# A change to a kernel

A Trainium2 kernel in raw Bass. Each change is traced through the code before it is run; then its result is given, and at the end why.

## The inputs

From the reference program:

~~~python
D_MODEL = 1024
BATCH = 1
SEQ = 512
DEPTH = 1
GRID_W = 64
CTX_LEN = 256
RET_HEADS = 4
RET_DK = D_MODEL // RET_HEADS
RET_DV = 2 * D_MODEL // RET_HEADS
RET_CHUNK = 128
DIFF_DH = 64
DIFF_HEADS = D_MODEL // (2 * DIFF_DH)
DIFF_DV = 2 * DIFF_DH
Q_BLOCK = 128
N_EXPERTS = 32
TOP_K = 4
D_FF = D_MODEL
SWIGLU_LIMIT = 7.0
SWIGLU_ALPHA = 1.702
MOE_BLOCK = 128
ROPE_BASE = 10000.0
EPS = 1e-6
RET_QK_W = RET_HEADS * RET_DK
RET_V_W = RET_HEADS * RET_DV
DIFF_QK_W = DIFF_HEADS * 2 * DIFF_DH
DIFF_V_W = DIFF_HEADS * DIFF_DV
IN_SPLITS = (RET_QK_W, RET_QK_W, RET_V_W, RET_V_W, DIFF_QK_W, DIFF_QK_W, DIFF_V_W, D_MODEL, D_MODEL)
IN_COLS = sum(IN_SPLITS)
kernel_name = "hybrid_retention_diffattn_moe_dit_block"
_drawn_inputs = setup_inputs
def setup_inputs(seed: int = 0) -> dict:
    key = jax.random.key(seed)
    ks = jax.random.split(key, 32)
    f32 = jnp.float32
    nrm = lambda k, shape, s: jax.random.normal(k, shape, f32) * s
    decay_base = jnp.asarray(np.log(2.0 ** (5 + np.arange(RET_HEADS)) - 1.0), f32)
    return {
        "x": nrm(ks[0], (BATCH, SEQ, D_MODEL), 1.0),
        "c": nrm(ks[1], (BATCH, D_MODEL), 1.0),
        "ctx": nrm(ks[2], (BATCH, CTX_LEN, D_MODEL), 1.0),
        "c_ctx": nrm(ks[3], (D_MODEL,), 1.0),
        "norm1_g": 1.0 + nrm(ks[4], (DEPTH, D_MODEL), 0.1),
        "norm2_g": 1.0 + nrm(ks[5], (DEPTH, D_MODEL), 0.1),
        "w_mod": nrm(ks[6], (DEPTH, D_MODEL, 6 * D_MODEL), 0.5 * D_MODEL ** -0.5),
        "b_mod": nrm(ks[7], (DEPTH, 6 * D_MODEL), 0.02),
        "w_in": nrm(ks[8], (DEPTH, D_MODEL, IN_COLS), D_MODEL ** -0.5),
        "ret_decay_logit": decay_base[None, None, :] + nrm(ks[9], (DEPTH, 2, RET_HEADS), 0.1),
        "ret_norm_g": 1.0 + nrm(ks[10], (DEPTH, RET_HEADS, RET_DV), 0.1),
        "diff_q_norm_g": 1.0 + nrm(ks[11], (DEPTH, DIFF_DH), 0.1),
        "diff_k_norm_g": 1.0 + nrm(ks[12], (DEPTH, DIFF_DH), 0.1),
        "diff_lambda": nrm(ks[13], (DEPTH, 4, DIFF_DH), 0.1),
        "diff_norm_g": 1.0 + nrm(ks[14], (DEPTH, DIFF_DV), 0.1),
        "w_br_ret": nrm(ks[15], (DEPTH, RET_V_W, D_MODEL), RET_V_W ** -0.5),
        "w_br_diff": nrm(ks[16], (DEPTH, DIFF_V_W, D_MODEL), DIFF_V_W ** -0.5),
        "w_out": nrm(ks[17], (DEPTH, D_MODEL, D_MODEL), D_MODEL ** -0.5),
        "router_w": nrm(ks[18], (DEPTH, D_MODEL, N_EXPERTS), D_MODEL ** -0.5),
        "router_b": nrm(ks[19], (DEPTH, N_EXPERTS), 0.01),
        "exp_w1": nrm(ks[20], (DEPTH, N_EXPERTS, D_MODEL, 2 * D_FF), D_MODEL ** -0.5),
        "exp_b1": nrm(ks[21], (DEPTH, N_EXPERTS, 2 * D_FF), 0.02),
        "exp_w2": nrm(ks[22], (DEPTH, N_EXPERTS, D_FF, D_MODEL), D_FF ** -0.5),
        "exp_b2": nrm(ks[23], (DEPTH, N_EXPERTS, D_MODEL), 0.02),
    }
def setup_inputs(seed=0):
    import zlib
    import numpy as np
    out = dict(_drawn_inputs(seed))
    spreads = {}
    factors = {'ret_norm_g': 3.147,
     'diff_q_norm_g': 5.822,
     'diff_k_norm_g': 6.012,
     'diff_lambda': 8.0,
     'diff_norm_g': 2.776,
     'router_b': 4.099,
     'exp_b1': 8.0,
     'exp_b2': 8.0}
    for name, (base, spread) in spreads.items():
        noise = np.random.default_rng([zlib.crc32(name.encode()), seed]).standard_normal(out[name].shape)
        drawn = base * np.exp(spread * noise) if base else spread * noise
        out[name] = __import__('jax').numpy.asarray(drawn.astype(out[name].dtype))
    for name, factor in factors.items():
        out[name] = (out[name] * factor).astype(out[name].dtype)
    return out
~~~

## The kernel

This version passes the check below. Parts that the changes do not touch are left out, as marked.

~~~python
import math
from contextlib import ExitStack
import concourse.bass as bass
from concourse import mybir
F32 = mybir.dt.float32
F32R = mybir.dt.float32r
BF16 = mybir.dt.bfloat16
I32 = mybir.dt.int32
U32 = mybir.dt.uint32
ALU = mybir.AluOpType
ACT = mybir.ActivationFunctionType
AX = mybir.AxisListType
P = 128
D = 1024
KC = D // P
L = 512
# ... lines 17 to 21 left out
COL = 512
KH = 4
NRAW = 2
RSLOTS = 4
# ... lines 26 to 32 stand in the diff
GRID_W = 64
GRID_H = L // GRID_W
DH = 64
# ... lines 36 to 44 left out
MAX_BLOCKS = L * TOP_K // P - 1 + N_EXPERTS
# ... lines 46 to 58 left out
V_AT, FILL_AT, BR_AT, NEXT_AT = ((K_AT[0] + d, K_AT[1] + d) for d in (2, 4, 6, 8))
OUT0 = DIFF0 + 24
def head_at(h):
# ... lines 62 to 67 stand in the diff
WIN = 2 * L - P
C_ROPE_R = C_WIN + WIN
C_ROPE_D = C_ROPE_R + 2 * GRID_H + 2 * GRID_W
# ... lines 71 to 76 left out
N_CONST = C_EYE3 + N_EXPERTS
A_WORDS = 17920
A_XT, A_X, A_SQ, A_MOD, A_BMOD = 0, 6144, 12288, 13824, 15872
# ... lines 80 to 87 left out
A_GFB, A_GAB, A_A2B, A_SH2B = 8192, 9216, 10240, 11264
# ... lines 89 to 95 left out
A_XG, A_Y, A_GS, A_TH, A_AC = 0, 1024, 2048, 3072, 9216
MOD_A = 2 * D // COL
# ... lines 98 to 117 left out
TURN0 = 6 * COL
HEAD0 = TURN0 + T
TURN_CUTS = ((COL, T), (0, COL))
def at(i, per, k):
    return i * per + k
def chunk(i, j):
    return j if isinstance(i, int) and i == 0 else i * MOE_N - (MOE_N - FIRST) + j
def rounds(i, j):
    first = (j if isinstance(i, int) and i == 0 else j - (MOE_N - FIRST)) % ERAW
    before = (first < MOD_SLOTS) + (first + MOD_SLOTS < MOD_N) + (first in OUT_RAW[::3])
    if isinstance(i, int) and i == 0:
        return before + j // ERAW
    return i * (MOE_N // ERAW) + before + (j - (MOE_N - FIRST)) // ERAW
def act_bank(i, hf):
    return 6 + hf if isinstance(i, int) and i == 0 else hf
def raw_slot(i, j):
    return j % ERAW if isinstance(i, int) and i == 0 else (j - (MOE_N - FIRST)) % ERAW
class Steps:
    def __init__(self, eng, sem, base=0):
        self.eng, self.sem, self.base, self.k = eng, sem, base, 0
# ... lines 138 to 142 left out
def extra_blocks(eng, n_items, item):
    some = N_EXPERTS + 3
    with eng.Fori(N_EXPERTS, some) as i:
        with eng.If(i < n_items):
            item(i)
    with eng.If(some < n_items):
        with eng.Fori(some, MAX_BLOCKS) as i:
            with eng.If(i < n_items):
                item(i)
def build(nc, a, scratch):
    mod_d, h2_d, list_d, acc_d, accr_d = scratch
    ctx = ExitStack()
    with ctx:
        def sb(name, shape, dt=F32):
            return ctx.enter_context(nc.sbuf_tensor(name, shape, dt))
        def sem(name):
            return ctx.enter_context(nc.semaphore(name))
        cst = sb("cst", [P, N_CONST])
        raw = sb("raw", [P, RSLOTS, KH, COL])
        whi = sb("whi", [P, NSPL, KH, COL], F32R)
        wlo = sb("wlo", [P, NSPL, KH, COL], F32R)
        hhi = sb("hhi", [P, KC, T], F32R)
# ... lines 165 to 171 stand in the diff
        ones = sb("ones", [P, 16])
        ss = sb("ss", [P, 16])
        sm = sb("sm", [P, 16])
        rs = sb("rs", [P, 16])
        rs2 = sb("rs2", [P, 8])
        half = sb("half", [P, 16])
        hsc = sb("hsc", [P, RET_HEADS, 8])
        hs = sb("hs", [P, 8])
        gqk = sb("gqk", [P, 2, DH])
        dng = sb("dng", [P, 1])
        lam = sb("lam", [P, 8])
        low_rows = sb("low_rows", [P, 1])
        nmx = sb("nmx", [P, 2, 2])
        den = sb("den", [P, 2, 2])
        rd = sb("rd", [P, 2, HG, 2])
        ratio = sb("ratio", [P, 2, 1])
        small = sb("small", [P, 32])
        def F(off, *shape):
            n = 1
            for s in shape:
                n *= s
            v = ar[:, off:off + n]
            if len(shape) == 1:
                return v
            names = "abc"[:len(shape)]
            return v.rearrange("p (%s) -> p %s" % (" ".join(names), " ".join(names)),
                               **{names[k]: shape[k] for k in range(len(shape) - 1)})
        ps = ctx.enter_context(nc.psum_tensor("ps", [P, 8, 512], F32))
        psf = ps[:, :, :].rearrange("p b n -> p (b n)")
        ident = cst[:, C_ID:C_ID + P]
        s_const = sem("s_const")
        s_cvec = sem("s_cvec")
# ... lines 204 to 215 left out
        e_hi = sem("e_hi")
        e_lo = sem("e_lo")
# ... lines 218 to 226 stand in the diff
        x_normed = sem("x_normed")
        x_turned = sem("x_turned")
# ... lines 229 to 320 left out
        pool_m = sem("pool_m")
# ... lines 322 to 328 left out
        cur_ready = sem("cur_ready")
# ... lines 330 to 340 left out
        act_hi = sem("act_hi")
        act_lo = sem("act_lo")
        y_out = sem("y_out")
# ... lines 344 to 349 stand in the diff
        gate_buf = [F(A_TMP, 2, COL)[:, c % 2, :] for c in range(KC)] + [F(A_OY + c % 7 * COL, COL) for c in range(KC)]
        hh = [h[:, :, :].rearrange("p a b -> p (a b)").rearrange("p (s k n) -> p s k n", s=3, k=KH) for h in (hhi, hlo)]
        bias = [hh[0][:, 2, q, :] for q in range(2)]
        sel = hh[0][:, 2, 2, 0:P]
        out_w = [[w[:, 0:KC, L:T], v[:, 0], v[:, 1], w[:, 0:KH, 0:L]] for w, v in ((hhi, whi), (hlo, wlo))]
        mod_slot = [raw[:, 1, :, :], raw[:, 2, :, :], raw[:, 3, :, :], F(A_MOD, KH, COL)]
        crow = F(A_XT, P)[0:2 * KC, :]
        piece = raw[:, 2, :, :].rearrange("p k n -> p (k n)").rearrange("p (a n) -> p a n", a=2)
        piece_acc, piece_b = (raw[:, 3, 2 * k:2 * k + 2, :].rearrange("p k n -> p (k n)") for k in range(2))
        e_raw = [raw[:, k, :, :] for k in range(RSLOTS)] + [F(A_EW + k * KH * COL, KH, COL) for k in range(2)]
        flat = lambda v: v.rearrange("p k n -> p (k n)")
        e_raw = [flat(v) for v in e_raw]
        e_whi = [flat(v) for v in (whi[:, 0, :, :], whi[:, 1, :, :], hh[0][:, 0], hh[0][:, 1])]
        e_wlo = [flat(v) for v in (wlo[:, 0, :, :], wlo[:, 1, :, :], hh[1][:, 0], hh[1][:, 1])]
        mhi = [yhi[:, c, :] if c < KH else hhi[:, c, 0:L] for c in range(KC)]
        mlo = [ylo[:, c, :] if c < KH else hlo[:, c, 0:L] for c in range(KC)]
        items_i = sb("items_i", [1, 2 * ITEMS], I32)
# ... lines 367 to 372 stand in the diff
        lgx = F(A_GAP + 4 * DH + 2 * N_EXPERTS + 32, 8)
        rt = [A_RT]
# ... lines 375 to 393 left out
        lrow = R(LT * TOP_K).bitcast(I32)
        lval = R(LT * TOP_K, 2).bitcast(I32)
        listsb = R(4 * N_EXPERTS, 2).bitcast(I32)
# ... lines 397 to 399 left out
        slots_i = F(A_SLOTS + P, P).bitcast(I32)
# ... lines 401 to 419 left out
        def _(sp):
# ... lines 421 to 435 left out
            for k, v in enumerate((a["c"].rearrange("o (k p) -> (o k) p", p=P), a["c_ctx"].rearrange("(k p) -> k p", p=P))):
                sp.dma_start(crow[k * KC:(k + 1) * KC, :], v).then_inc(s_cvec, 16)
            sp.dma_start(cst[:, C_ID:C_ID + P], a["consts"][:, C_ID:C_ID + P]).then_inc(s_cvec, 16)
            def load_mod(j):
                if j >= MOD_SLOTS:
                    sp.wait_ge(mod_used, j - MOD_SLOTS + 1)
                sp.dma_start(mod_slot[j % MOD_SLOTS], rows(w_mod, (j % 2) * KH * P, MOD_COLS[j // 2] * COL)).then_inc(
# ... lines 443 to 502 left out
            def load_out(k):
# ... lines 504 to 507 left out
                sp.dma_start(raw[:, OUT_RAW[k], :, :], rows(a["w_out"], kh * KH * P, c * COL)).then_inc(
# ... lines 509 to 525 left out
            sp.dma_start(F(A_GFB, D), mod_d[0:1, 5 * D:6 * D].broadcast_to((P, D))).then_inc(vec2, 16)
            for r in range(4):
                sp.dma_start(F(A_BSRC, D)[32 * r:32 * r + 32, :], a["exp_b1"][:, r // 2 * D:(r // 2 + 1) * D]).then_inc(b_loaded, 16)
            def one(e):
                return slice(e, e + 1) if isinstance(e, int) else bass.ds(e, 1)
            def load_w1(e, i, j):
# ... lines 532 to 534 left out
                elif not isinstance(i, int) or j >= ERAW:
                    sp.wait_ge(e_lo, chunk(i, j) - ERAW + 1)
                sp.dma_start(e_raw[raw_slot(i, j)], a["exp_w1"][one(e), j * P:(j + 1) * P, :].rearrange(
                    "o p n -> p (o n)")).then_inc(e_loaded[raw_slot(i, j)], 16)
            def load_w2(e, i, j, k):
                sp.wait_ge(e_lo, chunk(i, j) - ERAW + 1)
# ... lines 541 to 558 left out
            for j in range(ERAW, FIRST):
                load_w1(0, 0, j)
            with sp.Fori(1, N_EXPERTS) as i:
                for j in range(FIRST):
                    load_w1(i, i, j)
                for k in range(MOE_N - FIRST):
                    load_w2(i - 1, i, FIRST + k, k)
            sp.wait_ge(items_ready, 1)
            n_items = sp.value_load(count_i[0:1, 0:1], min_val=N_EXPERTS, max_val=MAX_BLOCKS)
            def extra(i):
                e = sp.value_load(items_i[0:1, bass.ds(i + ITEMS, 1)], min_val=0, max_val=N_EXPERTS - 1)
                e0 = sp.value_load(items_i[0:1, bass.ds(i + ITEMS - 1, 1)], min_val=0, max_val=N_EXPERTS - 1)
                for j in range(FIRST):
                    load_w1(e, i, j)
                for k in range(MOE_N - FIRST):
                    load_w2(e0, i, FIRST + k, k)
            extra_blocks(sp, n_items, extra)
            end = sp.value_load(count_i[0:1, 1:2], min_val=N_EXPERTS - 1, max_val=MAX_BLOCKS - 1)
# ... lines 577 to 583 stand in the diff
            st = Steps(pool, pool_pre)
            pool.dma_start(lgx[:, :], a["ret_decay_logit"].rearrange("o n -> o n").broadcast_to((P, 8))).then_inc(s_small, 16)
            pool.dma_start(lamt[:, :, :].rearrange("p a b -> p (a b)"),
                           a["diff_lambda"].broadcast_to((P, 4 * DH))).then_inc(s_small, 16)
# ... lines 588 to 594 stand in the diff
            st.did(pool.memset(linit[:, :, :], 0))
            st.did(pool.memset(cur[:, :], 0))
            st.wait()
            st.did(pool.iota(linit[:, :, 0:1], [[0, N_EXPERTS]], base=L, channel_multiplier=1))
            st.wait()
            def more_inputs():
                pool.dma_start(cst[:, P:N_CONST], a["consts"][:, P:N_CONST]).then_inc(s_const, 16)
# ... lines 602 to 611 left out
            def hold():
                pool.sem_inc(pool_tick, 1)
            def rstd(src, n, mean, st, out=None, m0=0):
                hold()
# ... lines 616 to 632 left out
            with pool.Fori(0, GROUPS) as g:
                for t in range(LT + TT):
# ... lines 635 to 637 left out
                    hold()
# ... lines 639 to 660 left out
            eye3 = cst[:, C_EYE3:C_EYE3 + N_EXPERTS]
            def list_tile(t):
                pool.wait_ge(route_ready, t + 1)
                for n in range(t * TOP_K, (t + 1) * TOP_K):
                    pool.indirect_dma_start(list_d, bass.IndirectOffsetOnAxis(ap=lrow[:, n:n + 1], axis=0),
                                            lval[:, n, :], None).then_inc(listed, 16)
            def gather(rows):
                pool.indirect_dma_start(F(A_XG, D), None, h2_d,
                                        bass.IndirectOffsetOnAxis(ap=rows, axis=0),
                                        bounds_check=L - 1, oob_is_err=False).then_inc(gathered, 16)
            firsti = first[:, :, :].bitcast(I32)
            for t in range(LT - 1):
                row_rstd(t)
            list_tile(0)
            row_rstd(LT - 1)
            pool.tensor_copy(sel, eye3[:, 0:1].broadcast_to((P, P))).then_inc(sel_ready, 1)
            list_tile(1)
            pool.wait_ge(first_ready, 1)
# ... lines 679 to 682 left out
            pool.tensor_copy(cur[:, :], firsti[:, 0, :]).then_inc(cur_ready, 1)
# ... lines 684 to 691 left out
            n_items = pool.value_load(count_i[0:1, 0:1], min_val=N_EXPERTS, max_val=MAX_BLOCKS)
            def next_sel(i, e1):
                pool.wait_ge(sel_used, i + 1)
                hold()
                pool.tensor_copy(sel, cst[:, bass.ds(e1 + C_EYE3, 1)].broadcast_to((P, P))).then_inc(sel_ready, 1)
            def next_gather(i, code2):
                pool.wait_ge(xt_turned, i * 2 + 4)
                pool.wait_ge(gathered, i * 16 + 32)
                hold()
                pool.tensor_copy(nxt[:, :], listsb[:, bass.ds(code2, 1), :].rearrange(
                    "p o w -> p (o w)")).then_inc(pool_m, 1)
                pool.wait_ge(pool_m, i + 1)
                hold()
                gather(nxt[:, 0:1])
            def scatter(i):
                pool.wait_ge(y_out, i + 1)
                hold()
                pool.indirect_dma_start(a["out"], bass.IndirectOffsetOnAxis(ap=cur[:, 0:1], axis=0),
                                        F(A_Y, D), None, bounds_check=L - 1, oob_is_err=False,
                                        compute_op=ALU.add).then_inc(y_added, 16)
                pool.wait_ge(y_added, i * 16)
                hold()
            def item(i):
                code = pool.value_load(items_i[0:1, bass.ds(i, 1)], min_val=0, max_val=4 * N_EXPERTS - 1)
                e1 = pool.value_load(items_i[0:1, bass.ds(i + ITEMS + 1, 1)], min_val=0, max_val=N_EXPERTS - 1)
                code2 = pool.value_load(items_i[0:1, bass.ds(i + 2, 1)], min_val=0, max_val=4 * N_EXPERTS - 1)
# ... lines 718 to 720 left out
                pool.tensor_copy(cur[:, :], listsb[:, bass.ds(code, 1), :].rearrange(
                    "p o w -> p (o w)")).then_inc(cur_ready, 1)
            next_sel(0, 1)
            pool.wait_ge(stored, 16 * LT)
            for t in range(LT):
                pool.wait_ge(gb_out, 2 * t + 2)
                hold()
                pool.indirect_dma_start(a["out"], bass.IndirectOffsetOnAxis(ap=lval[:, t * TOP_K, 0:1], axis=0),
                                        bias_rows[t], None, bounds_check=L - 1, oob_is_err=False,
                                        compute_op=ALU.add).then_inc(acc_init, 16)
            next_gather(0, 2)
            pool.wait_ge(acc_init, 16 * LT)
# ... lines 733 to 745 stand in the diff
                s = j % NRAW
                if not (isinstance(i, int) and per * i + base + j - RET0 < NSPL):
# ... lines 748 to 757 stand in the diff
                if t:
                    act.wait_ge(x_sq, t)
                act.activation(F(A_SQ, D), F(A_X, TT, D)[:, t, :], ACT.Square,
                               accum_out=ss[:, t:t + 1]).then_inc(x_sq, 1)
            def x_keep(t):
                for q in range(2):
                    act.wait_ge(x_turned, 2 * t + q + 1)
                    act.activation(F(A_XT, KC, T)[:, 4 * q:4 * q + 4, t * P:(t + 1) * P],
                                   ps[:, 4 + 2 * (t % 2) + q, :].rearrange("p (c n) -> p c n", c=4),
                                   ACT.Copy).then_inc(x_kept, 1)
# ... lines 768 to 779 left out
            def h_high(k):
                xt = F(A_XT, KC, T)[:, k, :]
                act.activation(hhi[:, k, 0:L], xt[:, 0:L], ACT.Identity,
                               bias=mcols[:, 0, k:k + 1], scale=mcols[:, 1, k:k + 1])
                act.activation(hhi[:, k, L:T], xt[:, L:T], ACT.Identity,
                               bias=mcols[:, 2, k:k + 1], scale=mcols[:, 3, k:k + 1]).then_inc(h_hi, 1)
# ... lines 786 to 800 left out
            def decay(h):
                act.wait_ge(r_head, at(h, 3, 3))
                act.activation(F(A_DEC, 1536)[:, 0:WIN], F(A_DEC, 1536)[:, 0:WIN], ACT.Exp).then_inc(r_exp, 1)
                act.activation(F(A_DEC, 1536)[:, WIN:WIN + 640], cst[:, C_WIN + 256:C_WIN + WIN], ACT.Exp,
                               scale=hs[:, 0:1], bias=hs[:, 2:3]).then_inc(r_exp, 1)
                act.activation(F(A_TMP, 1024)[:, 0:640], cst[:, C_WIN + 256:C_WIN + WIN], ACT.Exp,
                               scale=hs[:, 1:2], bias=hs[:, 3:4]).then_inc(r_exp, 1)
            def raw_out(f):
                act.activation(rawqk[:, f, :], ps[:, QK_BANKS[f], :], ACT.Copy,
                               scale=DK ** -0.5 if f < 2 else 1.0).then_inc(qk_out, 1)
            def k_out(h):
                raw_out(2)
                raw_out(3)
                act.activation(F(A_KT, 2, T)[:, :, L:T], ps[:, extra_k_bank(h), :].rearrange("p (c n) -> p c n", c=2),
                               ACT.Copy).then_inc(qk_out, 1)
            def tile_out(n, bank):
                act.activation(rawt[:, n % TT, :], ps[:, bank, :], ACT.Copy).then_inc(q_raw, 1)
# ... lines 818 to 821 left out
            def gate_tanh(n):
# ... lines 823 to 829 left out
                act.activation(gate_buf[n], ps[:, bank, :], ACT.Tanh, scale=0.5).then_inc(gg_tanh, 1)
# ... lines 831 to 837 left out
            for h in range(RET_HEADS):
# ... lines 839 to 841 left out
                for t in range(TT):
                    tile_end(b, 8 * h, t, TT)
                    act.activation(F(A_V, TT, DV)[:, t, :], ps[:, V_BANKS[t], :], ACT.Copy).then_inc(v_out, 1)
                hi(*DIFF, b + 3)
                hi(*DIFF, b + 4)
                for t in range(LT):
                    tile_end(b + 2, 8 * h + 5, t, LT)
                    act.activation(F(A_GATE, LT, DV)[:, t, :], ps[:, G_BANKS[t], :], ACT.Tanh,
                                   scale=0.5).then_inc(g_tanh, 1)
# ... lines 851 to 864 left out
                for c in range(4):
                    act.activation(yhi[:, c, :], ps[:, (5 + c) % 8, :], ACT.Identity,
                                   scale=hs[:, 4 + c:5 + c]).then_inc(yt_hi, 1)
# ... lines 868 to 888 left out
            def merged_high(c):
# ... lines 890 to 894 left out
                act.activation(mhi[c], F(A_ACC, KC, L)[:, c, :], ACT.Copy, scale=0.5).then_inc(m_hi, 1)
            for g in range(GROUPS):
                b = K_AT[g]
                def turned_q(n):
# ... lines 899 to 901 left out
                    act.activation(dst, ps[:, TURN_BANKS[g][n % 2], :].rearrange("p (c n) -> p c n", c=HG),
                                   ACT.Copy).then_inc(q_out, 1)
# ... lines 904 to 909 left out
                def turned_out(u):
                    for hf, (k0, k1) in enumerate(TURN_CUTS):
                        act.wait_ge(at_turned, at(g, 2 * NU, 2 * u + hf + 1))
                        act.activation(F(A_AT, 2, T)[:, u % 2, k0:k1], psf[:, TURN0 + k0:TURN0 + k1],
                                       ACT.Copy).then_inc(at_out, 1)
                def head_out(u):
                    qt, c = u // HG, u % HG
                    act.wait_ge(ov_done, at(g, NU, u + 1))
                    act.activation(F(A_DQT, HG, L)[:, c, qt * P:(qt + 1) * P],
                                   psf[:, HEAD0:HEAD0 + P], ACT.Copy,
                                   scale=rd[:, qt % 2, c, 0:1]).then_inc(ob_out, 1)
                def y_high(c):
                    act.wait_ge(yd_turned, at(g, HG, c + 1))
                    act.activation(yhi[:, c, :], ps[:, 1 + c, :], ACT.Identity, scale=dng[:, 0:1]).then_inc(yd_hi, 1)
# ... lines 924 to 933 left out
                for n, t in enumerate(V_SEQ[g]):
                    tile_end(b + 2, DONE_V[g], n, TT)
                    act.activation(F(A_DV, TT, 512)[:, t, :], ps[:, K_BANKS[g][t], :],
                                   ACT.Copy).then_inc(dv_out, 1)
# ... lines 938 to 970 left out
            def out_high(k):
# ... lines 972 to 979 left out
                act.activation(out_w[0][k], out_raw(k), ACT.Copy).then_inc(hi_made, 1)
# ... lines 981 to 1000 left out
            def x_columns(t, q):
# ... lines 1002 to 1005 left out
                act.activation(F(A_H2T, 2, KC, P)[:, t % 2, 4 * q:4 * q + 4, :],
                               ps[:, n, :].rearrange("p (c n) -> p c n", c=4), ACT.Copy).then_inc(h2_out, 1)
            def hi_e(i, j):
                if isinstance(i, int) and i == 0 and j < ESPL:
                    act.wait_ge(tile_done, DONE_OUT + 2 * LT)
                else:
                    act.wait_ge(e_used, chunk(i, j) - ESPL + 1)
                s = raw_slot(i, j)
                act.wait_ge(e_loaded[s], rounds(i, j) * 16 + 16)
                act.activation(e_whi[j % ESPL], e_raw[s], ACT.Copy).then_inc(e_hi, 1)
            xthi = yhi[:, 0:2, :].rearrange("p a (k n) -> p (a k) n", n=P)
            acthi = ylo[:, 0:2, :].rearrange("p a (k n) -> p (a k) n", n=P)
            def x_high(n):
                for q in range(2):
                    act.wait_ge(xt_turned, n * 2 + q + 1)
                    act.activation(xthi[:, 4 * q:4 * q + 4, :], ps[:, q, :].rearrange("p (c n) -> p c n", c=4),
                                   ACT.Copy).then_inc(xt_hi, 1)
            def glu(i):
                act.wait_ge(e_used, chunk(i, FIRST - 1) + 1)
                act.activation(F(A_GS, D), psf[:, 2 * COL:4 * COL], ACT.Silu, scale=ALPHA).then_inc(glu_done, 1)
            def act_high(i):
                for hf in range(2):
                    act.wait_ge(act_turned, i * 2 + hf + 1)
                    act.activation(acthi[:, 4 * hf:4 * hf + 4, :], ps[:, act_bank(i, hf), :].rearrange("p (c n) -> p c n", c=4),
                                   ACT.Copy, scale=1.0 / ALPHA).then_inc(act_hi, 1)
            def item(i):
                for j in range(AHEAD, ESPL):
                    hi_e(i, j)
                if isinstance(i, int):
                    act.sem_inc(y_out, 1)
                act_high(i - 1)
                for j in range(ESPL, MOE_N - 1):
                    hi_e(i, j)
                glu(i)
                hi_e(i, MOE_N - 1)
                x_high(i + 1)
                for j in range(AHEAD):
# ... lines 1043 to 1053 left out
            x_columns(2, 1)
            gate_exp(2)
            x_columns(3, 0)
# ... lines 1057 to 1063 stand in the diff
            bsrc = F(A_BSRC, D)
            act.activation(bsrc[64:128, :], bsrc[64:128, :], ACT.Identity, bias=ones[64:128, 0:1]).then_inc(bias_hi, 1)
            act.wait_ge(bias_hi, 1)
            for q in range(2):
                act.activation(bias[q], bsrc[:, q * COL:(q + 1) * COL], ACT.Copy).then_inc(bias_hi, 1)
# ... lines 1069 to 1072 left out
            act.activation(b23[0:32, :], b2, ACT.Copy).then_inc(gb_hi, 1)
            act.activation(b23[64:96, :], b2, ACT.Copy).then_inc(gb_hi, 1)
            act.wait_ge(route_step, 5)
            act.activation(dense3[0:32, :], ps[0:N_EXPERTS, 7, :], ACT.Copy).then_inc(gb_hi, 1)
            act.activation(dense3[32:64, :], ps[0:N_EXPERTS, 7, :], ACT.Copy).then_inc(gb_hi, 1)
            def bias_out(t):
# ... lines 1079 to 1083 left out
                for c in range(2):
                    act.activation(bias_rows[t][:, c * COL:(c + 1) * COL], ps[:, 6 + c, :],
                                   ACT.Copy).then_inc(gb_out, 1)
            for j in range(ESPL, FIRST - 1):
                hi_e(0, j)
            bias_out(0)
            hi_e(0, FIRST - 1)
# ... lines 1091 to 1097 left out
            for j in range(LT - 2, AHEAD):
# ... lines 1099 to 1103 left out
            n_items = act.value_load(count_i[0:1, 0:1], min_val=N_EXPERTS, max_val=MAX_BLOCKS)
            extra_blocks(act, n_items, item)
            end = act.value_load(count_i[0:1, 1:2], min_val=N_EXPERTS - 1, max_val=MAX_BLOCKS - 1)
            act_high(end)
            for j in range(AHEAD, ESPL):
                hi_e(end + 1, j)
        @block.vector
        def _(dve):
# ... lines 1112 to 1118 left out
                                ALU.subtract).then_inc(lo_made, 1)
            def branch_ready(base, per, i, j, done, n, f):
                if f % 4 == 3:
# ... lines 1122 to 1133 stand in the diff
                dve.wait_ge(mod_used, 2 * n + 2)
                V.tensor_tensor(bm[0:2, c, :], ps[0:2, c, :], bm[0:2, c, :], ALU.add).then_inc(mod_rows, 1)
# ... lines 1136 to 1171 left out
            st.did(V.tensor_scalar(hsc[:, :, 2:3], lf, float(C), None, ALU.mult))
            st.did(V.tensor_scalar(hsc[:, :, 3:4], lb, float(L), None, ALU.mult))
# ... lines 1174 to 1176 left out
            def mod_columns(n):
                ks = slice(KH * n, KH * n + KH)
# ... lines 1179 to 1335 left out
            def norm_a(g, n):
# ... lines 1337 to 1347 left out
                if t < LT:
# ... lines 1349 to 1351 left out
                    halves = lambda v: v.rearrange("p (g s d) -> p g s d", s=2, d=16)
# ... lines 1353 to 1533 left out
            def scale_rows(t, c0=0, c1=2):
                cols = slice(c0 * COL, c1 * COL)
# ... lines 1536 to 1612 left out
            def lo_e(i, j):
                s = raw_slot(i, j)
                dve.wait_ge(e_hi, chunk(i, j) + 1)
                dve.wait_ge(e_loaded[s], rounds(i, j) * 16 + 16)
                V.tensor_tensor(e_wlo[j % ESPL], e_raw[s], e_whi[j % ESPL].bitcast(F32),
                                ALU.subtract).then_inc(e_lo, 1)
# ... lines 1619 to 1689 left out
            V.tensor_tensor(b2, b2, F(A_GFB, D)[0:N_EXPERTS, :], ALU.mult).then_inc(b2_scaled, 1)
            xthi = yhi[:, 0:2, :].rearrange("p a (k n) -> p (a k) n", n=P)
            xtlo = yhi[:, 2:4, :].rearrange("p a (k n) -> p (a k) n", n=P)
            acthi = ylo[:, 0:2, :].rearrange("p a (k n) -> p (a k) n", n=P)
            actlo = ylo[:, 2:4, :].rearrange("p a (k n) -> p (a k) n", n=P)
# ... lines 1695 to 1700 left out
            def activate(i, between):
                dve.wait_ge(e_used, chunk(i, FIRST - 1) + 1)
# ... lines 1703 to 1709 left out
            def act_low(i):
                for hf in range(2):
                    dve.wait_ge(act_hi, i * 2 + hf + 1)
                    V.scalar_tensor_tensor(out=actlo[:, 4 * hf:4 * hf + 4, :],
                                           in0=ps[:, act_bank(i, hf), :].rearrange("p (c n) -> p c n", c=4),
                                           scalar=1.0 / ALPHA,
                                           in1=acthi[:, 4 * hf:4 * hf + 4, :].bitcast(F32), op0=ALU.mult,
                                           op1=ALU.subtract).then_inc(act_lo, 1)
            def give_y(i, last):
                dve.wait_ge(cur_ready, i + 1)
                dve.wait_ge(e_used, last + 1)
                V.scalar_tensor_tensor(out=F(A_Y, D), in0=psf[:, 6 * COL:8 * COL], scalar=cur[:, 1:2].bitcast(F32),
                                       in1=F(A_GFB, D), op0=ALU.mult, op1=ALU.mult).then_inc(y_out, 1)
            def item(i):
                for j in range(AHEAD, ESPL):
                    lo_e(i, j)
                act_low(i - 1)
                if not isinstance(i, int):
                    give_y(i - 2, chunk(i - 1, MOE_N - 1))
                for j in range(ESPL, MOE_N - 1):
                    lo_e(i, j)
                activate(i, lambda: lo_e(i, MOE_N - 1))
                x_low(i + 1)
                for j in range(AHEAD):
# ... lines 1734 to 1739 left out
            for q in range(2):
                V.scalar_tensor_tensor(out=bias[q], in0=bias[q].bitcast(F32), scalar=low_rows[:, 0:1],
                                       in1=F(A_BSRC, D)[:, q * COL:(q + 1) * COL], op0=ALU.mult,
# ... lines 1743 to 1748 left out
            for j in range(KH, FIRST):
# ... lines 1750 to 1754 left out
            for j in range(LT - 2, AHEAD):
# ... lines 1756 to 1758 left out
                item(i)
            dve.wait_ge(items_ready, 1)
# ... lines 1761 to 1771 stand in the diff
                return pe.matmul(out, lhsT, rhs, start=start, stop=stop, skip_group_check=skip)
            def split_ready(base, per, i, j):
                pe.wait_ge(lo_made, at(i, per, base - RET0 + j + 1))
            def proj_tokens(base, per, i, j0, tiles, bank, ready=None, half=None, xh=None, xl=None,
# ... lines 1776 to 1778 left out
                for kh in range(2):
# ... lines 1780 to 1787 left out
                    for kq, t in order:
# ... lines 1789 to 1792 left out
                        wh, wl = whi[:, j % NSPL, kq, :], wlo[:, j % NSPL, kq, :]
                        lh, ll = xh[kk][:, t * P:(t + 1) * P], xl[kk][:, t * P:(t + 1) * P]
                        mm(o, lh, wh, kk == 0, False)
                        mm(o, lh, wl, False, False)
                        last = mm(o, ll, wh, False, kk == KC - 1)
# ... lines 1798 to 1804 left out
            def branch(base, per, i, j0, done, ready, bank, free=None):
                for jj in range(2):
# ... lines 1807 to 1810 left out
                    for f, kq in order:
# ... lines 1812 to 1815 left out
                        wh = whi[:, j % NSPL, kq, f * P:(f + 1) * P]
                        wl = wlo[:, j % NSPL, kq, f * P:(f + 1) * P]
                        o = ps[:, bank(4 * jj + f), :]
                        mm(o, wh, yhi[:, kq, :], kq == 0, False)
                        mm(o, wh, ylo[:, kq, :], False, False)
                        last = mm(o, wl, yhi[:, kq, :], False, kq == KH - 1)
                        if kq == KH - 1:
                            last.then_inc(done if f < 3 else w_used, 1)
            def gates(j0, bank, ready, between=None):
                for kh in range(2):
# ... lines 1826 to 1829 left out
                    for kq, f in order:
# ... lines 1831 to 1833 left out
                        wh = whi[:, j % NSPL, kq, f * P:(f + 1) * P]
                        wl = wlo[:, j % NSPL, kq, f * P:(f + 1) * P]
                        o = ps[:, bank[f], :]
                        mm(o, wh, hhi[:, kk, 0:L], kk == 0, False)
                        mm(o, wh, hlo[:, kk, 0:L], False, False)
                        last = mm(o, wl, hhi[:, kk, 0:L], False, kk == KC - 1)
                        if kk == KC - 1:
                            last.then_inc(gate_done if f < 3 else w_used, 1)
                        if between and kh == 0 and f == 3:
                            between(kk)
# ... lines 1844 to 1851 stand in the diff
                    kk = KH * (j % 2) + kq
                    last = mm(ps[0:2, MOD_COLS[j // 2], :], ct[:, :, kk], mod_slot[j % MOD_SLOTS][:, kq, :], kk == 0, kk == KC - 1)
                last.then_inc(mod_used, 1)
            def turn_x_tile(t):
# ... lines 1856 to 1858 left out
                for q in range(2):
                    for c in range(4):
                        k = 4 * q + c
                        last = pe.transpose(ps[:, 4 + 2 * (t % 2) + q, c * P:(c + 1) * P],
                                            F(A_X, TT, D)[:, t, k * P:(k + 1) * P], ident)
                    last.then_inc(x_turned, 1)
            def turn_mod(n):
                pe.wait_ge(mod_rows, 2 * n + 2)
                for m in range(2 * KH):
                    col = (MOD_COLS[2 * n + m // KH] * KH + m % KH) * P
                    last = pe.transpose(ps[:, 3 * n, 2 * m:2 * m + 2], F(A_BMOD, 2 * D)[0:2, col:col + P],
                                        ident[0:2, 0:2])
# ... lines 1871 to 1882 left out
            def head_qk(h, s):
# ... lines 1884 to 1886 left out
                for kk in range(KC):
# ... lines 1888 to 1891 left out
                    for c in range(2):
                        wh, wl = sh[:, kk, c * P:(c + 1) * P], sl[:, kk, c * P:(c + 1) * P]
                        o = ps[:, QK_BANKS[2 * s + c], :]
                        first, end = kk == 0, kk == KC - 1
                        mm(o, wh, hhi[:, kk, 0:L], first, False)
                        mm(o, wh, hlo[:, kk, 0:L], False, False)
# ... lines 1898 to 2104 left out
            def out_part(t, c, kh):
# ... lines 2106 to 2108 left out
                for kq in range(KH):
                    kk = KH * kh + kq
                    o = ps[:, 2 * t + c, :]
                    wh, wl = out_columns(out_w[0], k, kq), out_columns(out_w[1], k, kq)
# ... lines 2113 to 2209 left out
            acthi = ylo[:, 0:2, :].rearrange("p a (k n) -> p (a k) n", n=P)
            actlo = ylo[:, 2:4, :].rearrange("p a (k n) -> p (a k) n", n=P)
# ... lines 2212 to 2228 left out
            def up(i, between=None):
                pe.wait_ge(sel_ready, i + 1)
                pe.wait_ge(e_lo, chunk(i, 0) + 1)
# ... lines 2232 to 2239 left out
                for kk in range(KC):
                    if kk:
                        pe.wait_ge(e_lo, chunk(i, kk) + 1)
# ... lines 2243 to 2246 left out
                    for b in range(4):
                        o = ps[:, 2 + b, :]
                        cols = slice(b * COL, (b + 1) * COL)
                        wh, wl = e_whi[kk % ESPL][:, cols], e_wlo[kk % ESPL][:, cols]
                        mm(o, xthi[:, kk, :], wh, late and kk == 0, False)
                        mm(o, xthi[:, kk, :], wl, False, False)
                        last = mm(o, xtlo[:, kk, :], wh, False, kk == KC - 1)
# ... lines 2254 to 2256 left out
            def down(i, at_i, j0):
                pe.wait_ge(act_lo, i * 2 + 2)
                pe.wait_ge(y_out, i + 1)
                for k in range(MOE_N - FIRST):
                    j = j0 + k
                    pe.wait_ge(e_lo, chunk(at_i, j) + 1)
                    for q in range(2):
                        kk = 2 * k + q
                        for c in range(2):
                            o = ps[:, 6 + c, :]
                            cols = slice(q * D + c * COL, q * D + (c + 1) * COL)
                            wh, wl = e_whi[j % ESPL][:, cols], e_wlo[j % ESPL][:, cols]
                            mm(o, acthi[:, kk, :], wh, kk == 0, False)
                            mm(o, acthi[:, kk, :], wl, False, False)
                            last = mm(o, actlo[:, kk, :], wh, False, kk == KC - 1)
                    last.then_inc(e_used, 1)
            def item(i):
                up(i)
                pe.wait_ge(gathered, i * 16 + 32)
                pe.wait_ge(act_lo, i * 2)
                turn_x()
                down(i - 1, i, FIRST)
                turn_act(i)
            pe.wait_ge(route_ready, LT)
            pe.wait_ge(dense_ready, LT)
            for t in range(LT):
# ... lines 2283 to 2288 stand in the diff
            pe.wait_ge(xt_lo, 1)
            def bias_part(kk):
# ... lines 2291 to 2297 left out
                for c in range(2):
                    last = mm(ps[:, 6 + c, :], dense3[:, t * P:(t + 1) * P], b23[:, c * COL:(c + 1) * COL], True, True)
# ... lines 2300 to 2304 left out
            pe.wait_ge(xt_lo, 4)
            with pe.Fori(1, N_EXPERTS) as i:
                item(i)
# ... lines 2308 to 2314 stand in the diff
    "ret_norm_g": (RET_HEADS, DV), "diff_q_norm_g": (1, DH), "diff_k_norm_g": (1, DH),
    "diff_lambda": (1, 4 * DH), "diff_norm_g": (1, 2 * DH), "w_br_ret": (2 * D, D), "w_br_diff": (D, D),
    "w_out": (D, D), "router_w": (D, N_EXPERTS), "router_b": (1, N_EXPERTS),
# ... lines 2318 to 2374 left out
~~~

## The check

Each version is built for the chip and then run in the instruction-level simulator with its race detector on. The run must end, and the outputs must be finite and agree with the reference within bounds. A version can fail by a data race, a semaphore race, a deadlock, NaN or inf, wrong values, a read of memory that it has not written, or a refusal by the build. The simulator fills memory that was never written with NaN and refuses most reads of bytes that still belong to an earlier tile.

## Change 1, to the kernel above

~~~diff
--- before.py
+++ after.py
@@ -26,7 +26,7 @@
 NSPL = 2
 ERAW = 6
 ESPL = 4
-AHEAD = 3
+AHEAD = 2
 RET_HEADS = 4
 DK = D // RET_HEADS
 DV = 2 * D // RET_HEADS
@@ -62,6 +62,7 @@
     return 2 + HEAD_N * h
 MOE0, MOE_N = OUT0 + 4, 12
 FIRST = 8
+WARM = 32
 C_ID = 0
 C_TRI = C_ID + P
 C_WIN = C_TRI + P
@@ -165,7 +166,6 @@
         hlo = sb("hlo", [P, KC, T], F32R)
         yhi = sb("yhi", [P, KH, L], F32R)
         ylo = sb("ylo", [P, KH, L], F32R)
-        yfree = nc.alloc_sbuf_tensor_at("yfree", [P, KH, L], F32, offset=138720)
         ar = sb("ar", [P, A_WORDS])
         ct = sb("ct", [P, 2, KC])
         mcols = sb("mcols", [P, 5, KC])
@@ -218,9 +218,7 @@
         e_used = sem("e_used")
         dve_pre = sem("dve_pre")
         pool_pre = sem("pool_pre")
-        c_turned = sem("c_turned")
-        c_tanh = sem("c_tanh")
-        c_silu = sem("c_silu")
+        c_made = sem("c_made")
         mod_rows = sem("mod_rows")
         x_sq = sem("x_sq")
         x_rstd = sem("x_rstd")
@@ -344,6 +342,8 @@
         y_added = sem("y_added")
         b2_scaled = sem("b2_scaled")
         last_added = sem("last_added")
+        half_summed = sem("half_summed")
+        half_out = sem("half_out")
         bias_hi = sem("bias_hi")
         bias_lo = sem("bias_lo")
         stored = sem("stored")
@@ -367,6 +367,7 @@
         count_i = sb("count_i", [1, 2], I32)
         cur = sb("cur", [P, 2], I32)
         nxt = sb("nxt", [P, 2], I32)
+        half_rows = sb("half_rows", [P, 2], I32)
         lamt = F(A_GAP, 4, DH)
         linit = F(A_GAP + 4 * DH, N_EXPERTS, 2).bitcast(I32)
         lgt = F(A_GAP + 4 * DH + 2 * N_EXPERTS, 4, 8)
@@ -577,7 +578,7 @@
             e_end = sp.value_load(items_i[0:1, bass.ds(end + ITEMS, 1)], min_val=0, max_val=N_EXPERTS - 1)
             for k in range(MOE_N - FIRST):
                 load_w2(e_end, end + 1, k, k)
-            sp.wait_ge(last_added, 16)
+            sp.wait_ge(last_added, 32)
             sp.wait_ge(stored, 16 * LT)
         @block.gpsimd
         def _(pool):
@@ -588,7 +589,6 @@
             pool.dma_start(F(A_BMOD, 2 * D)[0:2, :], a["b_mod"][:, 0:2 * D].broadcast_to((2, 2 * D))).then_inc(s_norm, 16)
             pool.dma_start(mcols[:, 4, :], a["norm1_g"].rearrange("o (k p) -> p (o k)", p=P),
                            allow_slow_non_contiguous=True).then_inc(s_norm, 16)
-            pool.memset(yfree[:, 2, :], 0.5)
             pool.memset(half[:, :], -0.5)
             pool.memset(ones[:, :], 1.0)
             st.did(pool.memset(small[:, :], 0.0))
@@ -733,13 +733,21 @@
             with pool.Fori(1, N_EXPERTS) as i:
                 item(i)
             extra_blocks(pool, n_items, item)
+            pool.wait_ge(cur_ready, n_items)
+            hold()
+            for c in range(2):
+                pool.tensor_scalar(half_rows[:, c:c + 1], cur[:, 0:1], 2.0, float(c), ALU.mult, ALU.add).then_inc(pool_m, 1)
+            pool.wait_ge(pool_m, n_items + 2)
+            hold()
             pool.wait_ge(gathered, n_items * 16 + 32)
             hold()
-            pool.wait_ge(y_out, n_items + 1)
-            hold()
-            pool.indirect_dma_start(a["out"], bass.IndirectOffsetOnAxis(ap=cur[:, 0:1], axis=0),
-                                    F(A_Y, D), None, bounds_check=L - 1, oob_is_err=False,
-                                    compute_op=ALU.add).then_inc(last_added, 16)
+            halves = a["out"].rearrange("t (c n) -> (t c) n", c=2)
+            for c in range(2):
+                pool.wait_ge(half_out, c + 1)
+                hold()
+                pool.indirect_dma_start(halves, bass.IndirectOffsetOnAxis(ap=half_rows[:, c:c + 1], axis=0),
+                                        F(A_Y, D)[:, c * COL:(c + 1) * COL], None, bounds_check=2 * L - 1,
+                                        oob_is_err=False, compute_op=ALU.add).then_inc(last_added, 16)
         @block.scalar
         def _(act):
             def hi(base, per, i, j):
@@ -748,10 +756,9 @@
                     act.wait_ge(w_used, at(i, per, base - RET0 + j - NSPL + 1))
                 act.wait_ge(raw_loaded[s], at(i, 16 * per // NRAW, 16 * (base // NRAW + j // NRAW + 1)))
                 act.activation(whi[:, j % NSPL, :, :], raw[:, s, :, :], ACT.Copy).then_inc(hi_made, 1)
-            act.wait_ge(s_cvec, 48)
-            act.wait_ge(c_turned, 1)
+            act.wait_ge(c_made, 1)
             act.activation(ct[:, :, :].rearrange("p a k -> p (a k)"), ps[:, 7, 0:2 * KC], ACT.Tanh,
-                           scale=0.5).then_inc(c_tanh, 1)
+                           scale=0.5).then_inc(c_made, 1)
             def x_squares(t):
                 if t % 2 == 0:
                     act.wait_ge(s_x[t // 2], 32)
@@ -1057,7 +1064,6 @@
             row_squares(3)
             x_columns(3, 1)
             gate_exp(3)
-            act.activation(yfree[:, 3, 0:8], cst[:, 0:8], ACT.Copy)
             hi_e(0, 0)
             hi_e(0, 1)
             act.wait_ge(b_loaded, 64)
@@ -1122,12 +1128,12 @@
                     dve.wait_ge(w_used, at(i, per, base - RET0 + j + f // 4 + 1))
                 else:
                     dve.wait_ge(done, at(n, 6, f // 4 * 3 + f % 4 + 1))
-            dve.wait_ge(c_tanh, 1)
+            dve.wait_ge(c_made, 2)
             st.did(V.scalar_tensor_tensor(out=ct[:, :, :], in0=ct[:, :, :], scalar=1.0,
                                           in1=ps[:, 7, 0:2 * KC].rearrange("p (a k) -> p a k", a=2),
                                           op0=ALU.add, op1=ALU.mult))
             st.wait()
-            V.tensor_scalar(ct[:, :, :], ct[:, :, :], 0.5, None, ALU.mult).then_inc(c_silu, 1)
+            V.tensor_scalar(ct[:, :, :], ct[:, :, :], 0.5, None, ALU.mult).then_inc(c_made, 1)
             bm = F(A_BMOD, MOD_A, COL)
             def mod_row(n):
                 c = MOD_COLS[n]
@@ -1761,11 +1767,16 @@
             n_items = dve.value_load(count_i[0:1, 0:1], min_val=N_EXPERTS, max_val=MAX_BLOCKS)
             extra_blocks(dve, n_items, item)
             end = dve.value_load(count_i[0:1, 1:2], min_val=N_EXPERTS - 1, max_val=MAX_BLOCKS - 1)
+            give_y(end - 1, chunk(end, MOE_N - 1))
             act_low(end)
-            give_y(end - 1, chunk(end, MOE_N - 1))
             for j in range(AHEAD, ESPL):
                 lo_e(end + 1, j)
-            give_y(end, chunk(end + 1, MOE_N - FIRST - 1))
+            dve.wait_ge(cur_ready, end + 1)
+            for c in range(2):
+                dve.wait_ge(half_summed, c + 1)
+                V.scalar_tensor_tensor(out=F(A_Y, D)[:, c * COL:(c + 1) * COL], in0=ps[:, 6 + c, :],
+                                       scalar=cur[:, 1:2].bitcast(F32), in1=F(A_GFB, D)[:, c * COL:(c + 1) * COL],
+                                       op0=ALU.mult, op1=ALU.mult).then_inc(half_out, 1)
         @block.tensor
         def _(pe):
             def mm(out, lhsT, rhs, start, stop, skip=False):
@@ -1844,8 +1855,8 @@
                     if kh == 0:
                         last.then_inc(w_used, 1)
             pe.wait_ge(s_cvec, 48)
-            pe.transpose(ps[:, 7, 0:2 * KC], crow[:, :], ident[0:2 * KC, 0:2 * KC]).then_inc(c_turned, 1)
-            pe.wait_ge(c_silu, 1)
+            pe.transpose(ps[:, 7, 0:2 * KC], crow[:, :], ident[0:2 * KC, 0:2 * KC]).then_inc(c_made, 1)
+            pe.wait_ge(c_made, 3)
             def mod_product(j):
                 pe.wait_ge(e_loaded[j % MOD_SLOTS], 16 * (j // MOD_SLOTS + 1))
                 for kq in range(KH):
@@ -2283,6 +2294,8 @@
                 last = pe.transpose(ps[0:N_EXPERTS, 7, t * P:(t + 1) * P], dense[:, t, 2:2 + N_EXPERTS], ident)
             last.then_inc(route_step, 1)
             pe.wait_ge(first_ready, 1)
+            for n in range(WARM):
+                pe.transpose(ps[:, 2, 0:P], ident, ident)
             pe.wait_ge(items_ready, 1)
             pe.wait_ge(gathered, 16)
             turn_x()
@@ -2308,7 +2321,21 @@
             n_items = pe.value_load(count_i[0:1, 0:1], min_val=N_EXPERTS, max_val=MAX_BLOCKS)
             extra_blocks(pe, n_items, item)
             end = pe.value_load(count_i[0:1, 1:2], min_val=N_EXPERTS - 1, max_val=MAX_BLOCKS - 1)
-            down(end, end + 1, 0)
+            pe.wait_ge(act_lo, end * 2 + 2)
+            pe.wait_ge(y_out, end + 1)
+            for c in range(2):
+                for k in range(MOE_N - FIRST):
+                    if c == 0:
+                        pe.wait_ge(e_lo, chunk(end + 1, k) + 1)
+                    for q in range(2):
+                        kk = 2 * k + q
+                        o = ps[:, 6 + c, :]
+                        cols = slice(q * D + c * COL, q * D + (c + 1) * COL)
+                        wh, wl = e_whi[k % ESPL][:, cols], e_wlo[k % ESPL][:, cols]
+                        mm(o, acthi[:, kk, :], wh, kk == 0, False)
+                        mm(o, acthi[:, kk, :], wl, False, False)
+                        last = mm(o, actlo[:, kk, :], wh, False, kk == KC - 1)
+                last.then_inc(half_summed, 1)
 _INS = {
     "x": (L, D), "c": (1, D), "ctx": (C, D), "c_ctx": (D,), "norm1_g": (1, D), "norm2_g": (1, D),
     "w_mod": (D, 6 * D), "b_mod": (1, 6 * D), "w_in": (D, 11 * D), "ret_decay_logit": (1, 8),
~~~

### Trace

1. The hunks in order.
 - `AHEAD` goes from 3 to 2, `WARM = 32` is new.
 - `yfree` and its two writes (a Pool memset, an ACT copy) are removed.
 - `c_turned`, `c_tanh`, `c_silu` become one `c_made`, and ACT loses its `s_cvec` wait.
 - `half_summed`, `half_out` and `half_rows` (8 bytes per partition) are new. The semaphore count is -3 +1 +2 = 0.
 - SP waits for `last_added` 32.
 - Pool computes `half_rows` and sends two 512-column scatters.
 - DVE moves `give_y(end - 1, ...)` before `act_low(end)` and splits the last scaling over banks 6 and 7.
 - PE adds 32 transposes into bank 2 and splits the last down product by bank.

2. `c_made`. PE does `pe.transpose(ps[:, 7, 0:2 * KC], ...).then_inc(c_made, 1)` (value 1). ACT waits 1 and adds one (2). DVE waits 2 and its last operation gives 3. PE waits 3. Could a wait be met by a different increment? Each increment is issued behind the wait on the previous value, so the values 1, 2, 3 have one producer each. ACT's removed `act.wait_ge(s_cvec, 48)` is covered: its inputs here are bank 7, and PE itself waited `s_cvec` 48 before the transpose. Closed.

3. `yfree`. Its only printed uses are the declaration, `pool.memset(yfree[:, 2, :], 0.5)` and the ACT copy into `yfree[:, 3, 0:8]`, all deleted. No wait or increment hangs on them: neither had a `then_inc`. Could a read through overlapping storage have needed the 0.5? The tensor sits at fixed offset 138720, whose neighbour cannot be computed because `N_CONST` is incomplete. The printed users of `yhi` and `ylo` write before reading, among them the `yt_hi` and `yd_hi` copies, then `xthi` by `x_high`, `acthi` by `act_high`. No printed reader needs it.

4. `AHEAD = 2`, steady state. ACT in item i issues chunks AHEAD..3, `act_high(i - 1)`, chunks 4..10, `glu`, chunk 11, `x_high(i + 1)`, then the block over `range(AHEAD)`. Concatenated, the next item's chunks run 0,1 | 2,3 instead of 0,1,2 | 3, so the order is unchanged in Fori items as far as the printed lines show. DVE has the same pattern. In the prologue `range(LT - 2, AHEAD)` becomes `range(2, 2)`, empty. Would chunk 2 of item 1 be missing or done twice? `item(1)` starts at j = 2, so it is done once there. The interleaved prologue lines for chunks 0 and 1 are left out, but the lower bound 2 says where they stop. At the tail, item `end` leaves chunks 0 and 1 made and the tail makes 2 and 3 on both engines.

5. Tail `e_used`. The new product no longer increments `e_used`. Who needs it? Total before the tail is 8 + 12*end. `hi_e(end + 1, 3)` waits for chunk(end+1, 3) - 4 + 1 = 12*(end+1) - 4 + 3 - 3 = 12*end + 8, exactly that total. The old last `give_y` that waited further is gone. SP's tail waits on `e_lo`. For end = 31 the total is 380 and the greatest wait is 380. Closed.

6. DVE order. `give_y(end - 1, chunk(end, 11))` waits `cur_ready` end and `e_used` 12*end + 8. Does that depend on `act_low(end)`? PE's `down(end - 1, end, FIRST)` needs `act_lo` 2*end, from `act_low(end - 1)` inside item end, and `e_lo` for chunks 8..11 of end, also inside it. Pool's `cur_ready` = end follows its item end-1, whose scatter waits `y_out` = end, met by ACT's one increment plus `give_y(0)` to `give_y(end - 2)`. No cycle. ACT's `act_high(end)` then needs `turn_act(end)`, which PE issues after that down product.

7. PE tail. It waits `act_lo` 2*end + 2 and `y_out` end + 1. The second is met after `give_y(end - 1)` read banks 6 and 7, so the overwrite is ordered. For c = 0 it waits `e_lo` for k = 0..3; the four chunks occupy slots 0..3 and nothing refills them, so c = 1 may reread them. Starts occur at kk = 0 and ends at kk = 7 in each bank. DVE reads bank 6 after `half_summed` 1 while PE writes bank 7. The Trainium skill's page on PSUM gives collisions and cleared bits per bank and quadrant, so different banks are safe. The increment is on the final matmul, and matmuls complete in program order.

8. `A_Y`. DVE writes halves after `cur_ready` end + 1 = n_items. Pool raises that only after `scatter(end)` waited `y_added` end*16 (the scatters of items 1..end give that total; the calls themselves are in left-out lines). So the previous DMA has finished reading `A_Y` and adding to `out`. Scatter c = 0 reads columns 0..511 while DVE writes 512..1023: disjoint bytes.

9. `half_rows`. Pool waits `cur_ready` n_items: one initial copy plus items 1..n-1, which is n. `pool_m` stood at n_items (`next_gather(0)` to `next_gather(n - 1)`), two more make n_items + 2, the value waited. All printed increments are Pool's own. Values are 2r and 2r + 1 in fp32, exact below 2^24, with SBUF operands on GpSimd. Padding rows come from `base=L` with a channel step, 512..639, giving 1024..1279. These exceed `bounds_check=2 * L - 1` = 1023 and are skipped as before. Row 511 gives 1022 and 1023, in range.

10. The two scatters. `halves` is `[1024, 512]`, contiguous, each source `[128, 512]`. Are they in conflict, both accumulating and in flight together? The skill's DMA page warns of accumulates on the same bytes. Even rows and odd rows are different bytes, and rows within one list are distinct tokens. Each adds 16 to `last_added`; SP waits the full 32, so no intermediate count is interpreted. The `half_out` waits 1 and 2 follow DVE's two writes.

11. Warm-up. After `pe.wait_ge(first_ready, 1)`, 32 fp32 transposes write `ps[:, 2, 0:P]` from `ident`, long since loaded. Is bank 2 still being read? PE has already waited for `route_ready` LT and `dense_ready` LT, so output and router results of all tiles are consumed as far as those waits tell. ACT's next printed PSUM reads are banks 0 and 1 (`x_high`), bank 7 (`dense3`) and 6 and 7 (`bias_out`). One gap remains: `items_ready` comes after these writes, and the DVE lines that build the items are left out. A bank 2 read there would collide. Nothing printed shows one.

12. Do the warm-up bits harm `up(0)`? The first product in `up` starts with `late and kk == 0`; otherwise the left-out bias product must start the bank. Item 1 onward also meets set bits in bank 2 from earlier items, so starting the group cannot depend on cleared bits there. For item 0 the assignment of `late` is left out, but banks 2 to 5 already carried matmul results from `out_part`, so set bits are no new condition.

13. SBUF grows by 8 bytes plus padding; the total cannot be formed from the printed lines.

14. No fault is established. The riskiest new access is the bank 2 warm-up before `items_ready`, resting on `pe.wait_ge(route_ready, LT)` with `pe.wait_ge(first_ready, 1)`. Next is the early overwrite of banks 6 and 7, closed by `pe.wait_ge(y_out, end + 1)`. The forecast is a pass, with a possible PSUM race in unseen item-building lines as the main doubt.

Verdict before the run: it passes the check (chance of passing: 82 in 100).

### Result

The version passed the check.

## Why change 1 passed

A near version failed with a data race:

~~~text
RaceCondition: Single-core race (core 0)
WRITE(yfree_49) without proper synchronization with prior op READ(yhi) which is PE instruction #4393, but this WRITE is only synchronized with PE instructions through #4377.
Prior Instruction I-10374 :  PE Matmult out=[dt.float32@ps_set+3072:[[4096, 128], [1, 512]]] in=[dt.float32r@wlo_set+1024:[[4096, 128], [1, 512]], dt.float32r@yhi_set+1408:[[2048, 128], [1, 128]]] start_tensor_calc=False stop_tensor_calc=False tile_size=(128, 128) tile_position=(0, 0) 
Current Instruction I-1053 :  PL Memset out=[dt.float32@yfree_49_set+1024:[[2048, 128], [1, 512]]] mode=Const constant=1056964608 
~~~

From that version to this one (the hunks that bear on the fault; 13 others are left out):

~~~diff
--- before.py
+++ after.py
@@ -166,5 +167,4 @@
         yhi = sb("yhi", [P, KH, L], F32R)
         ylo = sb("ylo", [P, KH, L], F32R)
-        yfree = nc.alloc_sbuf_tensor_at("yfree", [P, KH, L], F32, offset=138720)
         ar = sb("ar", [P, A_WORDS])
         ct = sb("ct", [P, 2, KC])
@@ -671,5 +672,4 @@
             for t in range(LT - 1):
                 row_rstd(t)
-            pool.memset(yfree[:, 2, :], 0.5)
             list_tile(0)
             row_rstd(LT - 1)
~~~

The easiest place to break is the shared storage under `yfree`. The near version's message shows it. `yfree_49_set+1024` with 512 elements is `yfree[:, 2, :]`, and the conflicting read `yhi_set+1408` with 128 elements is `yhi[:, 2, 384:512]`. So the tensor at `offset=138720` lies over `yhi`.

The read is matmul #4393 (I-10374), into `ps_set+3072`, bank 6. With `mhi[2] = yhi[:, 2, :]` and `o = ps[:, 2 * t + c, :]`, it is likely `out_part` for t = 3, c = 0. There `pool.memset(yfree[:, 2, :], 0.5)` (I-1053) stood after `row_rstd(LT - 2)`, and Pool was ordered only through PE #4377. No wait covered the later reads.

The version judged deletes the allocation and both writes, so no Pool or ACT write reaches `yhi` by that name, and no printed reader used the 0.5. In the earlier passing kernel the memset stood among the first Pool instructions, before any printed producer of `yhi`; that position likely protected it, the exact wait being unprinted.

The rule, from the message, is that one engine's write must be synchronised with another engine's earlier reads of the same bytes, whatever name it uses.

The split tail holds through `pe.wait_ge(y_out, end + 1)` before banks 6 and 7 are rewritten, `half_summed` before each read and `half_out` before each scatter.

On a chip. No chip run of this version is shown, and a pass in the simulator leaves that open.

The trace in hindsight. The forecast was right. Step 3 decided the place that the near run exposes: it found every printed use of `yfree` deleted, with no increment or wait attached. It left the overlap open for want of `N_CONST`; the message settles it as `yhi`. Steps 5 to 9 close the tail, and their counts recompute: 380 for `end` = 31, `y_out` end + 1, `pool_m` n_items + 2, rows 1024 to 1279. Steps 4, 8, 11 and 12 rest partly on left-out lines, and step 14 took the bank 2 warm-up as the main doubt and did not mention the aliased storage. The pass settles the space left open in step 13 and, for the simulator only, the bank 2 doubt and the start of bank 2 in `up(0)`.

To carry over. When a change adds, moves or deletes a write through a tensor allocated at a fixed offset, find which other tensor owns those bytes and check that the write is ordered after that tensor's last earlier reader; for a deletion, check that nobody reads the value and that no wait counted on it.
